# A change to a kernel

A Trainium2 kernel in Tile. Each change is traced through the code before it is run; then its result is given, and at the end why.

## The inputs

From the reference program:

~~~python
D_MODEL = 1024
BATCH = 1
SEQ = 2048
DEPTH = 1
HEAD_DIM = 64
N_MIXERS = 4
GROUP_WIDTH = D_MODEL // N_MIXERS
GROUP_HEADS = GROUP_WIDTH // HEAD_DIM
CHUNK = 128
POOL_WINDOWS = (2, 4, 8, 16)
POOL_GROUPS = len(POOL_WINDOWS)
POOL_GROUP_DIM = GROUP_WIDTH // POOL_GROUPS
WINDOW = 128
SWA_Q_HEADS = GROUP_HEADS
SWA_KV_HEADS = 2
SWA_GROUP = SWA_Q_HEADS // SWA_KV_HEADS
SB_HEADS = GROUP_HEADS
SB_BLOCK = 128
N_BUCKETS = 32
MAX_DISTANCE = 128
D_FF = ((8 * D_MODEL // 3 + 255) // 256) * 256
EPS = 1e-6
IN_SIZES = (GROUP_WIDTH, GROUP_WIDTH, GROUP_WIDTH,
            GROUP_WIDTH, SWA_KV_HEADS * HEAD_DIM, SWA_KV_HEADS * HEAD_DIM,
            GROUP_WIDTH, GROUP_WIDTH, GROUP_WIDTH)
D_IN = sum(IN_SIZES)
kernel_name = "hybrid_parallel_headgroup_trunk"
_first_inputs = setup_inputs
_narrow_inputs = setup_inputs
~~~

The reference program's inputs, by name, type and shape:

~~~text
x: float32 [1, 2048, 1024]
w_in: float32 [1, 1024, 2048]
w_out: float32 [1, 1024, 1024]
sgu_w: float32 [1, 4, 128, 128]
sgu_b: float32 [1, 4, 128]
pool_w: float32 [1, 4, 64, 64]
pool_scale: float32 [1, 256]
swa_sinks: float32 [1, 4]
rel_bias: float32 [32, 4]
mix_out_gain: float32 [1, 1024]
norm_mix: float32 [1, 1024]
norm_ffn: float32 [1, 1024]
w_gate_up: float32 [1, 1024, 5632]
w_down: float32 [1, 2816, 1024]
norm_final: float32 [1024]
~~~

## The kernel

This version passes the check below.

~~~python
import math
from contextlib import ExitStack
import numpy as np
import concourse.bass as bass
import concourse.tile as tile
from concourse import mybir
F32 = mybir.dt.float32
F32R = mybir.dt.float32r
AF = mybir.ActivationFunctionType
ALU = mybir.AluOpType
PSUM = bass.MemoryType.PSUM
P = 128
T = 2048
D = 1024
KT = D // P
DFF = 2816
NF = DFF // P
HD = 64
CH = 512
NCH = T // CH
NB = T // P
SUB = 256
NS = T // SUB
EPS = 1e-6
NEG = -1e30
TCKW = dict(schedule_with_timeline_sim=True)
GELU_C = 2.0 * math.sqrt(2.0 / math.pi)
A_U, A_V, B_IN, C_Q, C_K, C_V, D_Q, D_K, D_V = 0, 256, 512, 768, 1024, 1152, 1280, 1536, 1792
def _t5_bucket(dist):
    df = np.maximum(dist, 1).astype(np.float32)
    large = 16 + (np.log(df / np.float32(16)) / np.float32(math.log(8.0)) * np.float32(16)).astype(np.int32)
    return np.where(dist < 16, dist, np.minimum(large, 31))
def _constants():
    c = {}
    c["ident"] = np.eye(P, dtype=np.float32)
    c["ones"] = np.ones((P, P), np.float32)
    c["stack"] = np.concatenate([np.eye(HD, dtype=np.float32)] * 2, 0)
    j = np.arange(384)
    dist = 255 - j
    inside = (dist >= 0) & (dist < P)
    b = _t5_bucket(np.clip(dist, 0, P - 1))
    oh = np.zeros((32, 384), np.float32)
    oh[b[inside], j[inside]] = 1.0
    c["onehot"] = oh
    c["outside"] = np.where(inside, 0.0, NEG).astype(np.float32)[None, :]
    win = np.array([2, 4, 8, 16])
    inv = np.zeros((P, 2), np.float32)
    head = np.zeros((P, 2, 16), np.float32)
    for g in range(4):
        rows = slice((g % 2) * HD, (g % 2) * HD + HD)
        inv[rows, g // 2] = 1.0 / win[g]
        head[rows, g // 2] = 1.0 / np.minimum(np.arange(16) + 1, win[g])
    c["inv"] = inv
    c["head"] = head
    return c
def _layout(inputs):
    f = {k: np.asarray(v, dtype=np.asarray(v).dtype) for k, v in inputs.items()}
    a = {}
    x = f["x"][0]
    a["x"] = x
    a["xT"] = x.T
    w = f["w_in"][0].reshape(KT, P, 2048).transpose(1, 0, 2)
    def cols(*ranges):
        return np.concatenate([w[:, :, lo:lo + n] for lo, n in ranges], 2)
    cm = [cols((o, P)) for o in (D_K, D_Q, B_IN, B_IN + P, D_K + P, D_Q + P, C_K, C_Q, C_Q + P)]
    a["w_cm"] = np.stack(cm, 0)
    a["w_v"] = cols((D_V, 256), (C_V, P))
    a["w_a"] = cols((A_U, 512))
    a["w_out"] = f["w_out"][0]
    gu = f["w_gate_up"][0].reshape(KT, P, 2, NF, P)
    a["w_gu"] = gu.transpose(3, 1, 2, 0, 4)
    a["w_down"] = f["w_down"][0]
    for n in ("norm_mix", "mix_out_gain"):
        a[n] = f[n][0].reshape(KT, P).T
    a["norm_ffn"] = f["norm_ffn"]
    a["norm_final"] = f["norm_final"][None, :]
    a["sgu_wT"] = f["sgu_w"][0].transpose(2, 0, 1)
    a["sgu_bT"] = f["sgu_b"][0].T
    a["pool_w"] = f["pool_w"][0]
    a["pool_scale"] = f["pool_scale"]
    a["swa_sinks"] = f["swa_sinks"]
    a["rel_bias"] = f["rel_bias"]
    for n, v in _constants().items():
        a["c_" + n] = v
    return {n: np.ascontiguousarray(v) for n, v in a.items()}
TB = 1024
NT = TB // P
KS = NCH + 1
ON_G = [(7, 1), (7, 3)]
MIX = 0.5
LEAD = 3
EARLY = False
def build(nc, tc, A):
    with ExitStack() as top:
        _build(nc, tc, A, top)
def _build(nc, tc, A, top):
    V, S, G = nc.vector, nc.scalar, nc.gpsimd
    def load(out, in_):
        nc.sync.dma_start(out, in_)
    const = top.enter_context(tc.tile_pool(name="const", bufs=1))
    dram = top.enter_context(tc.tile_pool(name="dram", bufs=1, space=bass.MemoryType.DRAM))
    yd = [dram.tile([SUB, D], F32, name=f"yd{s}") for s in range(NS)]
    vd = [dram.tile([CH, 256], F32, name=f"vd{c}") for c in range(NCH)]
    x2d = [dram.tile([CH, D], F32, name=f"x2d{c}") for c in range(NCH)]
    hn = [dram.tile([P, D], F32, name=f"hn{i}") for i in range(NB)]
    biasd = dram.tile([4, P, 384], F32, name="biasd")
    cd = [dram.tile([3, P, SUB], F32, name=f"cd{s}") for s in range(NS)]
    rbcd = [dram.tile([P, SUB], F32, name=f"rbcd{s}") for s in range(NS)]
    gmix = const.tile([P, KT], F32, name="gmix")
    load(gmix, A["norm_mix"])
    mhalf = const.tile([P, 16], F32, name="mhalf")
    G.memset(mhalf, -0.5)
    ident = const.tile([P, P], F32, name="ident")
    ones = const.tile([P, P], F32, name="ones")
    def rstd(out, ss, n, pool):
        k = ss.shape[-1]
        t = pool.tile([P, k], F32, name="rs_t", tag=f"rs{k}", bufs=2)
        V.tensor_scalar(t, ss, 1.0 / n, EPS, op0=ALU.mult, op1=ALU.add)
        G.tensor_tensor(out, t, mhalf[:, :k], op=ALU.pow)
    def normed(pool, x, g, out):
        ss = pool.tile([P, 1], F32, name="fss", tag="fss", bufs=2)
        S.activation(out, x, AF.Square, accum_out=ss)
        r = pool.tile([P, 1], F32, name="fr", tag="fr", bufs=2)
        rstd(r, ss, D, pool)
        V.scalar_tensor_tensor(out, x, r, g, op0=ALU.mult, op1=ALU.mult)
    psum = top.enter_context(tc.tile_pool(name="psum", bufs=2, space=PSUM))
    rx = const.tile([P, NB], F32, name="rx")
    with ExitStack() as ph1:
        c1 = ph1.enter_context(tc.tile_pool(name="c1", bufs=1, side="left"))
        sb = ph1.enter_context(tc.tile_pool(name="sb", bufs=2, side="left"))
        stack = c1.tile([P, HD], F32, name="stack")
        tfix = [c1.tile([P, CH + 1], F32, name=f"tfix{i}") for i in range(2)]
        for t in tfix:
            G.memset(t[:, CH:CH + 1], 1.0)
        tcount = [0]
        kstack = [c1.tile([P, KS, CH], F32R, name=f"kstack{h}") for h in range(2)]
        vstack = c1.tile([P, NB, 2, P], F32R, name="vstack")
        spare = []
        def raw_tile(shape, name):
            if spare and name == "wraw":
                tag, n = spare.pop(0)
                return sb.tile(shape, F32, name=name, tag=tag, bufs=n)
            return pp.tile(shape, F32, name=name, tag="raw", bufs=3)
        def stats(s):
            ss = pp.tile([P, 2], F32, name="ss")
            for i in range(2):
                b = 2 * s + i
                xt = raw_tile([P, D], "xt")
                load(xt, A["x"][b * P:(b + 1) * P, :])
                S.activation(xt, xt, AF.Square, accum_out=ss[:, i:i + 1])
            r = rx[:, 2 * s:2 * s + 2]
            rstd(r, ss, D, pp)
            bc = psum.tile([P, CH], F32, name="bc", tag="ms", bufs=1)
            for i in range(2):
                dg = pp.tile([P, P], F32, name="dg", tag="k1")
                V.tensor_scalar(dg, ident, rx[:, 2 * s + i:2 * s + i + 1], None, op0=ALU.mult)
                nc.tensor.matmul(bc[:, i * P:(i + 1) * P], ones, dg, start=True, stop=True)
            rbc = pp.tile([P, SUB], F32, name="rbc", tag="rbc", bufs=2)
            S.copy(rbc, bc[:, :SUB])
            load(rbcd[s], rbc)
            return rbc
        def stored_stats(s):
            rbc = pp.tile([P, SUB], F32, name="rbc", tag="rbc", bufs=2)
            load(rbc, rbcd[s])
            return rbc
        def make_h(s, on_v=()):
            tok = slice(s * SUB, (s + 1) * SUB)
            out = []
            for q in range(2):
                xr = raw_tile([P, 4, SUB], "xr")
                load(xr, A["xT"][q * CH:(q + 1) * CH, tok].rearrange("(k p) t -> p k t", p=P))
                h = pp.tile([P, 4, 2, SUB], F32R, name="h", tag="h", bufs=4)
                S.copy(h[:, :, 0], xr)
                (V if q in on_v else G).tensor_tensor(h[:, :, 1], xr, h[:, :, 0].bitcast(F32), op=ALU.subtract)
                out.append(h)
            return out
        def split_w(src, name, tag="w", bufs=4, eng=G, k0=0, step=KT):
            _, kt, n = src.shape
            w = (fa if tag == "wv" else pp).tile([P, 2, kt, n], F32R, name=name, tag=tag, bufs=bufs)
            per = min(kt, D // n, step)
            for k in range(0, kt, per):
                raw = raw_tile([P, per, n], "wraw")
                load(raw, src[:, k:k + per])
                g = gmix[:, k0 + k:k0 + k + per].rearrange("p (k o) -> p k o", o=1).broadcast_to([P, per, n])
                V.tensor_tensor(raw, raw, g, op=ALU.mult)
                S.copy(w[:, 0, k:k + per], raw)
                eng.tensor_tensor(w[:, 1, k:k + per], raw, w[:, 0, k:k + per].bitcast(F32), op=ALU.subtract)
            return w
        banks = ["mm", "mm", "z", "z", "tr", "tr"]
        def bank_of():
            return psum.tile([P, CH], F32, name="ps", tag=banks.pop(0) if banks else "mm")
        def proj_cm(h, w):
            ps = bank_of()
            o = ps[:, :SUB]
            for k in range(KT):
                hk = h[k // 4][:, k % 4]
                nc.tensor.matmul(o, w[:, 0, k], hk[:, 0], start=k == 0, stop=False)
                nc.tensor.matmul(o, w[:, 0, k], hk[:, 1], start=False, stop=False)
                nc.tensor.matmul(o, w[:, 1, k], hk[:, 0], start=False, stop=k == KT - 1)
            return o
        def proj_tm(h, w, n, i):
            ps = bank_of()
            o = ps[:, :n]
            t = slice(i * P, (i + 1) * P)
            for k in range(KT):
                hk = h[k // 4][:, k % 4, :, t]
                nc.tensor.matmul(o, hk[:, 0], w(k, 0), start=k == 0, stop=False)
                nc.tensor.matmul(o, hk[:, 0], w(k, 1), start=False, stop=False)
                nc.tensor.matmul(o, hk[:, 1], w(k, 0), start=False, stop=k == KT - 1)
            return o
        def scaled(ps, rbc):
            t = pp.tile([P, SUB], F32, name="sc", tag="k1")
            V.tensor_tensor(t, ps, rbc, op=ALU.mult)
            return t
        def dup_q(t, outs, cols):
            for h in range(2):
                q = outs[h]
                r = slice(h * HD, h * HD + HD)
                o = slice((1 - h) * HD, (1 - h) * HD + HD)
                S.copy(q[r, 0, cols], t[r])
                V.tensor_tensor(q[r, 1, cols], t[r], q[r, 0, cols].bitcast(F32), op=ALU.subtract)
                S.copy(q[o, :, cols], q[r, :, cols].bitcast(F32))
        def stack_k(t, outs):
            for h in range(2):
                r = slice(h * HD, h * HD + HD)
                o = slice((1 - h) * HD, (1 - h) * HD + HD)
                S.copy(outs[h][r], t[r])
                V.tensor_tensor(outs[h][o], t[r], outs[h][r].bitcast(F32), op=ALU.subtract)
        def put_v(b, src, scale=1.0):
            src = src.rearrange("p (h d) -> p h d", h=2)
            S.activation(vstack[:, b, :, 0:HD], src, AF.Copy, scale=scale)
            V.scalar_tensor_tensor(vstack[:, b, :, HD:P], src, scale, vstack[:, b, :, 0:HD].bitcast(F32),
                                   op0=ALU.mult, op1=ALU.subtract)
        def stick(c, pair, q):
            ysb = sb.tile([P, 4, 2, HD], F32, name="ysb", tag="ysb", bufs=1)
            acc = [None, None]
            carry = [[1.0] * 4 for _ in range(2)]
            def weights(h, j, i, out):
                n = P * (i + 1) if j == c else CH
                c0 = CH - n
                z = psum.tile([P, CH], F32, name="z", tag="z")
                qs = slice(i * P, (i + 1) * P)
                ks = kstack[h][:, (pair * NCH + j) % KS, :n]
                nc.tensor.matmul(z[:, :n], q[h][:, 0, qs], ks, start=True, stop=False)
                nc.tensor.matmul(z[:, :n], q[h][:, 1, qs], ks, start=False, stop=True)
                t = tfix[tcount[0] % 2]
                tcount[0] += 1
                S.activation(t[:, c0:CH], z[:, :n], AF.Sigmoid, scale=-0.125)
                spare_q = pair == 1 and c == NCH - 1 and i == 3
                w = sb.tile([P, CH], F32, name="s", tag="dq" if spare_q else "s", bufs=4 if spare_q else 6)
                S.activation(w[:, c0:], z[:, :n], AF.Sigmoid, scale=0.125)
                if j == c:
                    for tl, fill in ((t, 1.0), (w, 0.0)):
                        G.affine_select(out=tl[:, CH - P:CH], in_=tl[:, CH - P:CH], pattern=[[-1, P]],
                                        compare_op=ALU.is_gt, fill=fill, base=0, channel_multiplier=1)
                pr = sb.tile([P, CH + 1], F32, name="pr", tag="pr", bufs=2)
                V.tensor_tensor_scan(pr[:, c0:][:, ::-1], t[:, c0:][:, ::-1], t[:, c0:][:, ::-1],
                                     carry[h][i], op0=ALU.mult, op1=ALU.bypass)
                if j > 0:
                    carry[h][i] = sb.tile([P, 1], F32, name="cr", tag="cr", bufs=12)
                    S.copy(carry[h][i], pr[:, c0:c0 + 1])
                (G if (4 * pair + c, i) in ON_G else V).tensor_tensor(w[:, c0:], w[:, c0:], pr[:, c0 + 1:], op=ALU.mult)
                out.append(w)
            def turn(h, j, kb, wq):
                lo = kb if j == c else 0
                r = slice(lo * P, CH)
                tr = psum.tile([P, CH], F32, name="tr", tag="tr")
                for i in range(lo, 4):
                    col = (3 - i + kb) * P if j == c else kb * P
                    nc.tensor.transpose(tr[:, i * P:(i + 1) * P], wq[i][:, col:col + P], ident)
                wt = sb.tile([P, 2, CH], F32R, name="wt", tag="wt", bufs=2)
                S.copy(wt[:, 0, r], tr[:, r])
                V.tensor_tensor(wt[:, 1, r], tr[:, r], wt[:, 0, r].bitcast(F32), op=ALU.subtract)
                return h, j, kb, r, wt
            def values(h, j, kb, r, wt):
                vs = vstack[:, 4 * j + kb, h, :]
                first = j == c and kb == 0
                if first:
                    acc[h] = psum.tile([P, CH], F32, name="acc", tag="acc", bufs=1)
                nc.tensor.matmul(acc[h][:, r], vs, wt[:, 0, r], start=first, stop=False)
                nc.tensor.matmul(acc[h][:, r], vs, wt[:, 1, r], start=False, stop=j == 0 and kb == 3)
                if j == 0 and kb == 3:
                    finish(h)
            def finish(h):
                accs = sb.tile([P, CH], F32, name="accs", tag="accs", bufs=1)
                S.copy(accs, acc[h])
                yp = psum.tile([P, CH], F32, name="yp", tag="acc", bufs=1)
                for i in range(4):
                    nc.tensor.matmul(yp[:, i * HD:(i + 1) * HD], accs[:, i * P:(i + 1) * P], stack,
                                     start=True, stop=True)
                S.copy(ysb[:, :, h, :], yp[:, :4 * HD].rearrange("p (i d) -> p i d", d=HD))
            groups = [(h, j) for h in range(2) for j in range(c, -1, -1)]
            prev, late = None, None
            for g in groups + [None]:
                wq = []
                for i in range(4):
                    if g:
                        weights(*g, i, wq)
                        yield 0.45
                    if prev:
                        now = turn(*prev[0], i, prev[1])
                        yield 0.45
                        if late:
                            values(*late)
                            yield 0.45
                        late = now
                prev = (g, wq)
            values(*late)
            col = 768 + pair * P
            for i in range(2):
                load(yd[2 * c + i][:, col:col + P].rearrange("(b p) d -> p b d", p=P),
                     ysb[:, 2 * i:2 * i + 2].rearrange("p b h d -> p b (h d)"))
        def store_y(s, lo, hi, tile_):
            load(yd[s][:, lo:hi].rearrange("(b p) d -> p b d", p=P), tile_)
        def make_bias():
            work = raw_tile([P, D], "bwork")
            oh, rb, lh, om = work[:32, :384], work[:32, 896:900], work[:32, 768:896], work[:, 384:768]
            load(rb, A["rel_bias"])
            load(oh, A["c_onehot"])
            load(om, A["c_outside"].broadcast_to([P, 384]))
            for h in range(4):
                V.tensor_copy(lh, rb[:, h:h + 1].broadcast_to([32, P]))
                bp = psum.tile([P, CH], F32, name="bp", tag="ms", bufs=1)
                nc.tensor.matmul(bp[:, :384], lh, oh, start=True, stop=True)
                bs = raw_tile([P, 384], "bs")
                V.tensor_tensor(bs, bp[:, :384], om, op=ALU.add)
                load(biasd[h], bs)
        def mixer_c():
            sinks = fa.tile([P, 4], F32, name="sinks", bufs=1)
            load(sinks, A["swa_sinks"].broadcast_to([P, 4]))
            block = fa.tile([P, 24 * 256], F32, name="block", tag="wv", bufs=1)
            bias = block[:, 0:4 * 256].rearrange("p (h k) -> p h k", h=4)
            lgs = [block[:, (4 + 8 * i) * 256:(12 + 8 * i) * 256].rearrange("p (i h k) -> p i h k", i=2, h=4)
                   for i in range(2)]
            block_et = block[:, 20 * 256:22 * 256].rearrange("p (h k) -> p h k", h=2)
            block_cv = block[:, 22 * 256:22 * 256 + 3 * P].rearrange("p (b d) -> p b d", b=3)
            ck = fa.tile([P, 2, P + SUB], F32R, name="ck", tag="v", bufs=1)
            for h in range(4):
                flat = biasd[h].rearrange("p j -> (p j)")
                load(bias[:, h, :], flat[127:127 + P * 383].rearrange("(p j) -> p j", j=383)[:, :256])
            def bank(name):
                tag, n = {"z": (("mm", 2), ("z", 2)), "trc": (("ms", 1), ("tr", 2)),
                          "o": (("mm", 2), ("acc", 1))}[name][len(att)]
                return psum.tile([P, CH], F32, name=name, tag=tag, bufs=n)
            def both_halves(rows):
                n, w = rows.shape
                return rows.rearrange("(o d) t -> o d t", o=1).broadcast_to([2, n, w])
            last_ck = [ck]
            def keys(s):
                prev = last_ck[0]
                ck = att[0].tile([P, 2, P + SUB], F32R, name="ck", tag="ck") if att else prev
                last_ck[0] = ck
                if s > 0:
                    V.tensor_copy(ck[:, :, 0:P], prev[:, :, SUB:].bitcast(F32))
                kr = (att or [fa])[0].tile([P, 2, SUB], F32, name="kr", tag="ga")
                for g in range(2):
                    load(kr[:, g], both_halves(cd[s][0, g * HD:(g + 1) * HD, :]))
                S.copy(ck[:, :, P:], kr)
                V.tensor_tensor(ck[HD:, :, P:], kr[HD:], ck[HD:, :, P:].bitcast(F32), op=ALU.subtract)
                return ck
            def queries(s, g):
                pool = (att or [fa])[0]
                qr = pool.tile([P, 2, SUB], F32, name="qr", tag="ga")
                for hd in range(2):
                    load(qr[:, hd], both_halves(cd[s][1 + g, hd * HD:(hd + 1) * HD, :]))
                if att:
                    q = pool.tile([P, 2, 2, SUB], F32R, name="cq", tag="gb")
                    S.copy(q[:, :, 0], qr)
                    G.tensor_tensor(q[:, :, 1], qr, q[:, :, 0].bitcast(F32), op=ALU.subtract)
                    return [q[:, hd] for hd in range(2)]
                q = []
                for hd in range(2):
                    q.append(pool.tile([P, 2, SUB], F32R, name="cq", tag="gb"))
                    S.copy(q[hd][:, 0], qr[:, hd])
                    G.tensor_tensor(q[hd][:, 1], qr[:, hd], q[hd][:, 0].bitcast(F32), op=ALU.subtract)
                return q
            def swa(s):
                ck = keys(s)
                lg = lgs[s % 2]
                for g in range(2):
                    q = queries(s, g)
                    for i in range(2):
                        lo = P if s == 0 and i == 0 else 0
                        z = bank("z")
                        zv = z.rearrange("p (h k) -> p h k", h=2)
                        for hd in range(2):
                            for u in range(2):
                                nc.tensor.matmul(zv[:, hd, lo:], q[hd][:, u, i * P:(i + 1) * P],
                                                 ck[:, g, i * P + lo:i * P + 256], start=u == 0, stop=u == 1)
                        V.scalar_tensor_tensor(lg[:, i, 2 * g:2 * g + 2, lo:], zv[:, :, lo:], 0.125,
                                               bias[:, 2 * g:2 * g + 2, lo:], op0=ALU.mult, op1=ALU.add)
                        if lo:
                            V.memset(lg[:, i, 2 * g:2 * g + 2, :lo], NEG)
                        yield 0.5
                yield 0.0
                cv, ets = block_cv, [block_et] * 4
                if att:
                    cv = att[0].tile([P, 3, P], F32, name="cv", tag="cv")
                    ets = [att[0].tile([P, 2, 256], F32, name="et", tag="et") for _ in range(4)]
                if s > 0:
                    load(cv[:, 0, :], vd[(s - 1) // 2][(1 - s % 2) * SUB + P:(1 - s % 2) * SUB + 2 * P, P:])
                load(cv[:, 1:3, :], vd[s // 2][(s % 2) * SUB:(s % 2 + 1) * SUB, P:].rearrange("(b p) d -> p b d", p=P))
                nm = fa.tile([P, 2, 4], F32, name="nm", tag="nm")
                V.tensor_reduce(nm, lg, axis=mybir.AxisListType.X, op=ALU.max)
                sk = sinks.rearrange("p (o h) -> p o h", o=1).broadcast_to([P, 2, 4])
                V.tensor_tensor(nm, nm, sk, op=ALU.max)
                es = fa.tile([P, 2, 4], F32, name="es", tag="es")
                V.tensor_tensor(es, sk, nm, op=ALU.subtract)
                V.tensor_scalar(nm, nm, -1.0, None, op0=ALU.mult)
                S.activation(es, es, AF.Exp)
                su = fa.tile([P, 2, 4], F32, name="su", tag="su")
                for i in range(2):
                    for hd in range(4):
                        S.activation(lg[:, i, hd, :], lg[:, i, hd, :], AF.Exp, bias=nm[:, i, hd:hd + 1],
                                     accum_out=su[:, i, hd:hd + 1])
                V.tensor_tensor(su, su, es, op=ALU.add)
                V.reciprocal(su, su)
                for i in range(2):
                    b = 2 * s + i
                    blocks = [1] if b == 0 else [0, 1]
                    r = slice(blocks[0] * P, 256)
                    o = bank("o")
                    for g in range(2):
                        tr = bank("trc")
                        et = ets[2 * i + g]
                        trv = tr.rearrange("p (h k) -> p h k", h=2)
                        for hd in range(2):
                            for u in blocks:
                                nc.tensor.transpose(trv[:, hd, u * P:(u + 1) * P],
                                                    lg[:, i, 2 * g + hd, u * P:(u + 1) * P], ident)
                        S.copy(et[:, :, r], trv[:, :, r])
                        yield 0.45
                        for hd in range(2):
                            for u in blocks:
                                nc.tensor.matmul(o[:, (2 * g + hd) * HD:(2 * g + hd + 1) * HD],
                                                 et[:, hd, u * P:(u + 1) * P], cv[:, i + u, g * HD:(g + 1) * HD],
                                                 start=u == blocks[0], stop=u == 1)
                        yield 0.45
                    ob = o[:, :256].rearrange("p (h d) -> p h d", h=4)
                    sb_ = su[:, i, :].rearrange("p (h o) -> p h o", o=1).broadcast_to([P, 4, HD])
                    V.tensor_tensor(lg[:, i, 0].rearrange("p (h d) -> p h d", h=4), ob, sb_, op=ALU.mult)
                store_y(s, 512, 768, lg[:, :, 0])
            return swa
        def mixer_a():
            sgw = pp.tile([P, 4, P], F32, name="sgw", tag="cw", bufs=1)
            load(sgw, A["sgu_wT"])
            G.affine_select(out=sgw, in_=sgw, pattern=[[0, 4], [1, P]], compare_op=ALU.is_ge, fill=0.0, base=0,
                            channel_multiplier=-1)
            sgb = pp.tile([P, 4], F32, name="sgb", bufs=1)
            load(sgb, A["sgu_bT"])
            def gelu(ps, r):
                xs = fa.tile([P, 512], F32, name="xs", tag="ga")
                S.activation(xs, ps, AF.Copy, scale=r)
                q = fa.tile([P, 512], F32, name="gq", tag="gb")
                S.activation(q, ps, AF.Square, scale=r)
                V.tensor_scalar(q, q, 0.044715, 1.0, op0=ALU.mult, op1=ALU.add)
                V.tensor_tensor(q, q, xs, op=ALU.mult)
                S.activation(q, q, AF.Sigmoid, scale=GELU_C)
                G.tensor_tensor(q, q, xs, op=ALU.mult)
                return q
            def sgu(s, h, w):
                u = pp.tile([P, 2, 256], F32, name="u", tag="u", bufs=1)
                v = fa.tile([P, 2, 256], F32, name="v", tag="v", bufs=1)
                for i in range(2):
                    ps = proj_tm(h, w, 512, i)
                    yield 5.2
                    g = gelu(ps, rx[:, 2 * s + i:2 * s + i + 1])
                    V.tensor_copy(u[:, i, :], g[:, 0:256])
                    gv = g[:, 256:].rearrange("p (h d) -> p h d", h=4)
                    mu = pp.tile([P, 4], F32, name="mu", tag="mu")
                    V.tensor_reduce(mu, gv, axis=mybir.AxisListType.X, op=ALU.add)
                    V.tensor_scalar(mu, mu, -1.0 / HD, None, op0=ALU.mult)
                    mb = mu.rearrange("p (h o) -> p h o", o=1).broadcast_to([P, 4, HD])
                    V.tensor_tensor(gv, gv, mb, op=ALU.add)
                    sq = pp.tile([P, 256], F32, name="sq", tag="k1")
                    G.tensor_tensor(sq, g[:, 256:], g[:, 256:], op=ALU.mult)
                    vs = pp.tile([P, 4], F32, name="vs", tag="vs")
                    V.tensor_reduce(vs, sq.rearrange("p (h d) -> p h d", h=4), axis=mybir.AxisListType.X, op=ALU.add)
                    rv = pp.tile([P, 4], F32, name="rv", tag="rv")
                    rstd(rv, vs, HD, pp)
                    rb = rv.rearrange("p (h o) -> p h o", o=1).broadcast_to([P, 4, HD])
                    V.tensor_tensor(v[:, i, :].rearrange("p (h d) -> p h d", h=4), gv, rb, op=ALU.mult)
                yield 0.0
                for hd in range(4):
                    r = slice(hd * HD, (hd + 1) * HD)
                    m = psum.tile([P, CH], F32, name="m", tag="ms", bufs=1)
                    mv = m[:, :P].rearrange("p (i d) -> p i d", i=2)
                    nc.tensor.matmul(mv, sgw[:, hd, :], v[:, :, r], start=True, stop=True)
                    V.scalar_tensor_tensor(u[:, :, r], mv, sgb[:, hd:hd + 1], u[:, :, r], op0=ALU.add, op1=ALU.mult)
                store_y(s, 0, 256, u)
            return sgu
        def mixer_b():
            cw = pp.tile([P, 4, P], F32, name="cw", tag="cw", bufs=1)
            poolw, pscale = cw[:, 0:2], cw[:, 2:4]
            V.memset(poolw, 0.0)
            for g in range(4):
                r = slice((g % 2) * HD, (g % 2) * HD + HD)
                load(poolw[r, g // 2, r], A["pool_w"][g])
            load(pscale.rearrange("p t d -> p (t d)"), A["pool_scale"].broadcast_to([P, 256]))
            pinv = pp.tile([P, 2], F32, name="pinv", bufs=1)
            load(pinv, A["c_inv"])
            phead = pp.tile([P, 2, 16], F32, name="phead", bufs=1)
            load(phead, A["c_head"])
            hist = [pp.tile([P, 16], F32, name=f"hist{t}", bufs=1) for t in range(2)]
            for t in range(2):
                V.memset(hist[t], 0.0)
            def pool(s, h, ws, rbc):
                yb = pp.tile([P, 2, 256], F32, name="yb", tag="u", bufs=1)
                W = SUB + 16
                for t in range(2):
                    ps = proj_cm(h, ws[t])
                    yield 2.6
                    xs = fa.tile([P, W], F32, name="pxs", tag="ga")
                    V.tensor_copy(xs[:, 0:16], hist[t])
                    V.tensor_tensor(xs[:, 16:], ps, rbc, op=ALU.mult)
                    if s < NS - 1:
                        V.tensor_copy(hist[t], xs[:, SUB:])
                    cur = xs
                    sums = []
                    for step in ([1, 2] if t == 0 else [1, 2, 4, 8]):
                        nx = fa.tile([P, W], F32, name="pnx", tag="v" if step == 4 else "gb", bufs=1 if step == 4 else 2)
                        lo = 2 * step - 1
                        V.tensor_tensor(nx[:, lo:], cur[:, lo:], cur[:, lo - step:W - step], op=ALU.add)
                        sums.append(nx)
                        cur = nx
                    pl = pp.tile([P, SUB], F32, name="pl", tag="k1")
                    for half, sm in ((0, sums[-2]), (1, sums[-1])):
                        r = slice(half * HD, half * HD + HD)
                        V.scalar_tensor_tensor(pl[r], sm[r, 16:], pinv[r, t:t + 1], xs[r, 16:],
                                               op0=ALU.mult, op1=ALU.subtract)
                        if s == 0:
                            V.tensor_tensor(pl[r, :16], sm[r, 16:32], phead[r, t, :], op=ALU.mult)
                            V.tensor_tensor(pl[r, :16], pl[r, :16], xs[r, 16:32], op=ALU.subtract)
                    o = psum.tile([P, CH], F32, name="po", tag="ms", bufs=1)
                    for i in range(2):
                        nc.tensor.matmul(o[:, i * P:(i + 1) * P], pl[:, i * P:(i + 1) * P], poolw[:, t, :],
                                         start=True, stop=True)
                    sc = pscale[:, t].rearrange("p (o d) -> p o d", o=1).broadcast_to([P, 2, P])
                    V.tensor_tensor(yb[:, :, t * P:(t + 1) * P], o[:, :SUB].rearrange("p (i d) -> p i d", i=2), sc,
                                    op=ALU.mult)
                store_y(s, 256, 512, yb)
            return pool
        def load_wo():
            gout = ring.tile([P, KT], F32, name="gout", bufs=1)
            load(gout, A["mix_out_gain"])
            for k in range(KT):
                raw = ring.tile([P, D], F32, name="oraw", tag="raw", bufs=2)
                load(raw, A["w_out"][k * P:(k + 1) * P, :])
                w = ring.tile([P, 2, D], F32R, name="wo", tag="w")
                S.activation(w[:, 0], raw, AF.Copy, scale=gout[:, k:k + 1])
                V.scalar_tensor_tensor(w[:, 1], raw, gout[:, k:k + 1], w[:, 0].bitcast(F32),
                                       op0=ALU.mult, op1=ALU.subtract)
                wo.append(w)
                yield
        def split_T(src, dst, banks):
            for half in range(2):
                tag, n = banks[half]
                tr = psum.tile([P, CH], F32, name="ytr", tag=tag, bufs=n)
                for k in range(4):
                    kk = half * 4 + k
                    nc.tensor.transpose(tr[:, k * P:(k + 1) * P], src[:, kk * P:(kk + 1) * P], ident)
                trv = tr.rearrange("p (k t) -> p k t", k=4)
                S.copy(dst[half][:, :, 0, :], trv)
                V.tensor_tensor(dst[half][:, :, 1, :], trv, dst[half][:, :, 0, :].bitcast(F32), op=ALU.subtract)
        def fill_h(x, hT, i, b, banks):
            load(x, hn[b])
            split_T(x, halves(hT, i), banks)
        def halves(hT, i):
            return [hT[:, half * 4:half * 4 + 4, :, i * P:(i + 1) * P] for half in range(2)]
        def out_proj(op, wo, gffn):
            def prepare(b):
                y = op.tile([P, D], F32, name="y", tag="y")
                load(y, yd[b // 2][(b % 2) * P:(b % 2 + 1) * P, :])
                xr = op.tile([P, D], F32, name="xres", tag="xres")
                load(xr, A["x"][b * P:(b + 1) * P, :])
                ss = op.tile([P, 4], F32, name="oss", tag="oss")
                for m in range(4):
                    junk = fa.tile([P, 256], F32, name="junk", tag="vt", bufs=1)
                    S.activation(junk, y[:, m * 256:(m + 1) * 256], AF.Square, accum_out=ss[:, m:m + 1])
                r = op.tile([P, 4], F32, name="orr", tag="orr")
                rstd(r, ss, 256, op)
                for m in range(4):
                    V.tensor_scalar(y[:, m * 256:(m + 1) * 256], y[:, m * 256:(m + 1) * 256], r[:, m:m + 1], None,
                                    op0=ALU.mult)
                yT = [op.tile([P, 4, 2, P], F32R, name="yT", tag="yT", bufs=3) for _ in range(2)]
                split_T(y, yT, (("ms", 1), ("ms", 1)))
                return y, xr, yT
            def finish(b, y, xr):
                load(x2d[b // 4][(b % 4) * P:(b % 4 + 1) * P, :], xr)
                if b < TB // P:
                    normed(op, xr, gffn, y)
                    load(hn[b], y)
            yield -NS
            ready = prepare(0)
            for b in range(NB):
                y, xr, yT = ready
                if b + 1 < NB:
                    if (b + 1) % 2 == 0:
                        yield (b + 1) // 2 - NS
                    ready = prepare(b + 1)
                    yield 0.9
                for half in range(2):
                    cs = slice(half * CH, (half + 1) * CH)
                    ps = psum.tile([P, CH], F32, name="ops", tag="mm")
                    for k in range(KT):
                        yk = yT[k // 4][:, k % 4]
                        nc.tensor.matmul(ps, yk[:, 0, :], wo[k][:, 0, cs], start=k == 0, stop=False)
                        nc.tensor.matmul(ps, yk[:, 0, :], wo[k][:, 1, cs], start=False, stop=False)
                        nc.tensor.matmul(ps, yk[:, 1, :], wo[k][:, 0, cs], start=False, stop=k == KT - 1)
                    V.tensor_tensor(xr[:, cs], ps, xr[:, cs], op=ALU.add)
                    yield 5.5
                finish(b, y, xr)
        def new_q():
            return [sb.tile([P, 2, CH], F32R, name="dq", tag="dq", bufs=4) for _ in range(2)]
        def merge(main, fill, ratio):
            due = 0.0
            for cost in main:
                due += cost * ratio
                while due > 0:
                    got = next(fill, None)
                    if got is None:
                        due = -1e9
                    else:
                        due -= got
        def tokens(s):
            return slice(s * SUB, (s + 1) * SUB), slice((s % 2) * SUB, (s % 2 + 1) * SUB)
        fps = ExitStack()
        fas = ExitStack()
        fa = fas.enter_context(tc.tile_pool(name="feeda", bufs=2, side="right", reuse_waits="tile"))
        pp = fps.enter_context(tc.tile_pool(name="feed", bufs=2, side="right", reuse_waits="tile"))
        q, vts = {}, {}
        done, alone, projected = [0], [0], [0]
        att = []
        def attend(swa):
            late = iter(())
            for s in range(NS):
                while projected[0] <= s:
                    yield 0.1
                now = swa(s)
                for cost in now:
                    yield cost
                    if cost == 0.0:
                        break
                yield from late
                done[0] = s
                late = now
            yield from late
            done[0] = NS
        def keys_queries(n, s, h, rbc, w_k, w_q):
            half = slice((s % 2) * SUB, (s % 2 + 1) * SUB)
            stack_k(scaled(proj_cm(h, w_k), rbc), [k[:, n % KS, half] for k in kstack])
            yield 2.6
            dup_q(scaled(proj_cm(h, w_q), rbc), q[n], half)
            yield 2.6
        def feed():
            yield ("chunk", 0)
            spare.extend([("dq", 4)] * 4 + [("wt", 2)] * 2)
            hs = {0: make_h(0, (1,))}
            w_k = split_w(A["w_cm"][0], "w_k", eng=V, step=4)
            w_q = split_w(A["w_cm"][1], "w_q", eng=V)
            load(ident, A["c_ident"])
            load(ones, A["c_ones"])
            rbcs = {0: stats(0)}
            w_v = split_w(A["w_v"], "w_v", "wv", 1)
            w_b = [split_w(A["w_cm"][2 + t], f"w_b{t}", eng=V) for t in range(2)]
            spare.clear()
            load(stack, A["c_stack"])
            q[0] = new_q()
            pool = mixer_b()
            for s in range(NS):
                c = s // 2
                half = slice((s % 2) * SUB, (s % 2 + 1) * SUB)
                if s % 2 == 0 and c > 0:
                    yield ("chunk", c)
                    q[c] = new_q()
                hs[(s + 1) % NS] = make_h((s + 1) % NS)
                yield 0.5
                h = hs.pop(s) if s else hs.pop(0)
                rbc = rbcs.pop(s)
                yield from keys_queries(c, s, h, rbc, w_k, w_q)
                if s + 1 < NS:
                    rbcs[s + 1] = stats(s + 1)
                if s == NS - 1:
                    w_k1 = split_w(A["w_cm"][4], "w_k")
                    w_q1 = split_w(A["w_cm"][5], "w_q")
                vt = fa.tile([P, 2, 256], F32, name="vt", tag="vt", bufs=1)
                for i in range(2):
                    ps = proj_tm(h, lambda k, u: w_v[:, u, k], 384, i)
                    r = rx[:, 2 * s + i:2 * s + i + 1]
                    put_v(2 * s + i, ps[:, 0:P], r)
                    S.activation(vt[:, i, :], ps[:, P:], AF.Copy, scale=r)
                    yield 3.9
                load(vd[c][half, :].rearrange("(b p) d -> p b d", p=P), vt)
                if s == NS - 1:
                    w_a = [split_w(A["w_a"][:, 0:6], "w_a", "wv", 1)]
                yield from pool(s, h, w_b, rbc)
                if s == 3:
                    make_bias()
            w_a.append(split_w(A["w_a"][:, 6:8], "w_a", k0=6))
            w_c = [split_w(A["w_cm"][6], "w_c")]
            sgu = mixer_a()
            def wa(k, u):
                return w_a[k // 6][:, u, k % 6]
            def load_v(c):
                vts[c] = fa.tile([P, 4, P], F32, name="vt", tag="vt", bufs=1)
                load(vts[c], vd[c][:, 0:P].rearrange("(b p) d -> p b d", p=P))
            late = [iter(())]
            def gate(s):
                now = sgu(s, hs[s], wa)
                for cost in now:
                    yield cost
                    if cost == 0.0:
                        break
                yield from late[0]
                late[0] = now
            yield ("chunk", NCH)
            q[NCH] = new_q()
            hs[1] = make_h(1)
            yield 0.5
            load_v(0)
            yield from keys_queries(NCH, 0, hs[0], stored_stats(0), w_k1, w_q1)
            yield from keys_queries(NCH, 1, hs[1], stored_stats(1), w_k1, w_q1)
            for s in range(2):
                yield from gate(s)
                hs.pop(s)
                hs[s + 2] = make_h(s + 2)
                yield 0.5
            for s in (2, 3):
                yield from gate(s)
            for c in range(1, NCH):
                yield ("chunk", NCH + c)
                q[NCH + c] = new_q()
                load_v(c)
                for s in (2 * c, 2 * c + 1):
                    yield from keys_queries(NCH + c, s, hs.pop(s), stored_stats(s), w_k1, w_q1)
                    n = (s + 2) % NS
                    hs[n] = make_h(n)
                    yield 0.5
                if c + 1 < NCH:
                    for s in (2 * c + 2, 2 * c + 3):
                        yield from gate(s)
            yield from late[0]
            yield ("chunk", 2 * NCH)
            w_c += [split_w(A["w_cm"][6 + g], "w_c") for g in (1, 2)]
            sw.append(attend(mixer_c()))
            for s in range(NS):
                h = hs.pop(s)
                rbc = stored_stats(s)
                for g in range(3):
                    if g < 2:
                        st = pp.tile([P, g + 1, SUB], F32, name="st", tag=("k1", "u")[g], bufs=2 - g)
                    V.tensor_tensor(st[:, max(g - 1, 0)], proj_cm(h, w_c[g]), rbc, op=ALU.mult)
                    yield 2.6
                    if g != 1:
                        load(cd[s][g - g // 2:g + 1].rearrange("g p t -> p g t"), st)
                    for _ in range({4: 3, 5: 3, 6: 3}.get(s, 0) if not alone[0] else 0):
                        cost = next(sw[0])
                        if cost:
                            yield cost
                projected[0] = s + 1
                if s + 2 < NS:
                    hs[s + 2] = make_h(s + 2)
                    yield 0.5
        sw = []
        source = feed()
        reached = [0]
        def upto(limit):
            while reached[0] < limit:
                got = next(source, None)
                if got is None:
                    return
                if isinstance(got, tuple):
                    reached[0] = got[1]
                else:
                    yield got
        ratios = (38 / 10.8, 38 / 21.6, 38 / 32.4, 52 / 43.2, 31 / 10.8, 31 / 21.6, 1.0, 1.0)
        for n in range(2 * NCH):
            c, pair = n % NCH, n // NCH
            for _ in upto(n + 1):
                pass
            if pair:
                for i in range(4):
                    put_v(4 * c + i, vts[c][:, i, :])
            merge(stick(c, pair, q[n]), upto(n + 2 if n < 6 else 99), ratios[n])
        ph1.close()
        alone[0] = 1
        ring = top.enter_context(tc.tile_pool(name="ring", bufs=8, side="left", reuse_waits="tile"))
        deep = ExitStack()
        wo = []
        rows = load_wo()
        if EARLY:
            for _ in rows:
                pass
        for _ in upto(99):
            next(rows, None)
            for _ in range(LEAD):
                next(sw[0])
        for _ in rows:
            pass
        fps.close()
        att.append(deep.enter_context(tc.tile_pool(name="attend", bufs=2, side="left", reuse_waits="tile")))
        with tc.tile_pool(name="ph3", bufs=2, side="right", reuse_waits="tile") as p3:
            gf = att[0].tile([P, D], F32, name="gf", bufs=1)
            load(gf, A["norm_ffn"].broadcast_to([P, D]))
            hT = None
            todo = list(range(NT))
            def attended(cost):
                while cost > 0:
                    got = next(sw[0], None)
                    if got is None:
                        return False
                    cost -= got
                return True
            for cost in out_proj(p3, wo, gf):
                if cost < 0.0:
                    need = int(cost) + NS + 1
                    while done[0] < need:
                        next(sw[0], None)
                    continue
                if hT is None and not attended(cost * MIX):
                    deep.close()
                    fh = top.enter_context(tc.tile_pool(name="fh", bufs=1, side="left", reuse_waits="tile"))
                    hT = fh.tile([P, KT, 2, TB], F32R, name="hT", tag="hT")
                    gffn = fh.tile([P, D], F32, name="gffn", tag="g")
                    load(gffn, A["norm_ffn"].broadcast_to([P, D]))
                    hx = fa.tile([P, 6, D], F32, name="hx", tag="wv", bufs=1)
                elif hT is not None and todo and cost > 1:
                    i = todo.pop(0)
                    fill_h(hx[:, i % 6], hT, i, i, (("z", 2), ("z", 2)))
            for i in todo:
                fill_h(hx[:, i % 6], hT, i, i, (("z", 2), ("z", 2)))
        fas.close()
    with ExitStack() as ph4:
        fp = ph4.enter_context(tc.tile_pool(name="fp", bufs=2, side="right", reuse_waits="tile"))
        def fsplit(src):
            raw = ring.tile([P, D], F32, name="fraw", tag="raw", bufs=2)
            load(raw, src)
            w = ring.tile([P, 2, D], F32R, name="fw", tag="w")
            S.copy(w[:, 0], raw)
            G.tensor_tensor(w[:, 1], raw, w[:, 0].bitcast(F32), op=ALU.subtract)
            return w
        def row_rstd(x):
            ss = fp.tile([P, 2], F32, name="fss", tag="fss")
            junk = fp.tile([P, CH], F32, name="junk", tag="sg")
            for half in range(2):
                S.activation(junk, x[:, half * CH:(half + 1) * CH], AF.Square, accum_out=ss[:, half:half + 1])
            V.tensor_tensor(ss[:, 0:1], ss[:, 0:1], ss[:, 1:2], op=ALU.add)
            r = fp.tile([P, 1], F32, name="fr", tag="fr")
            rstd(r, ss[:, 0:1], D, fp)
            return r
        def next_x(i):
            b = NT + i
            rows = x2d[b // 4][(b % 4) * P:(b % 4 + 1) * P, :]
            x = fp.tile([P, D], F32, name="h2", tag="h2")
            load(x, rows)
            r = row_rstd(x)
            V.scalar_tensor_tensor(x, x, r, gffn, op0=ALU.mult, op1=ALU.mult)
            load(hn[b], x)
        for blk in range(T // TB):
            xa = []
            acts = []
            for f in range(NF):
                ws = [fsplit(A["w_gu"][f, :, u].rearrange("p k m -> p (k m)")) for u in range(2)]
                pss = [[psum.tile([P, CH], F32, name="gu", tag=("mm", "z")[u]) for _ in range(2)] for u in range(2)]
                def gate_up(u, ns):
                    for k in range(KT):
                        sl = slice(k * P, (k + 1) * P)
                        for wi, hi in ((0, 0), (0, 1), (1, 0)):
                            for n in ns:
                                nc.tensor.matmul(pss[u][n], ws[u][:, wi, sl], hT[:, k, hi, n * CH:(n + 1) * CH],
                                                 start=k == 0 and wi == 0 and hi == 0, stop=k == KT - 1 and wi == 1)
                if f == 0 or f == NF - 1 and blk == 0:
                    for n in range(2):
                        for u in range(2):
                            gate_up(u, (n,))
                else:
                    for u in range(2):
                        gate_up(u, (0, 1))
                if f == 0:
                    for b in range(blk * NT, (blk + 1) * NT):
                        x = fp.tile([P, D], F32, name="xa", tag="xa", bufs=NT)
                        load(x, x2d[b // 4][(b % 4) * P:(b % 4 + 1) * P, :])
                        xa.append(x)
                if blk == 0 and 0 < f <= NT:
                    next_x(f - 1)
                a = [fp.tile([P, 2, CH], F32R, name="act", tag="act", bufs=5) for _ in range(2)]
                for n in range(2):
                    sg = fp.tile([P, CH], F32, name="sg", tag="sg")
                    S.activation(sg, pss[0][n], AF.Sigmoid)
                    V.tensor_tensor(sg, pss[0][n], sg, op=ALU.mult)
                    V.tensor_tensor(sg, pss[1][n], sg, op=ALU.mult)
                    S.copy(a[n][:, 0], sg)
                    V.tensor_tensor(a[n][:, 1], sg, a[n][:, 0].bitcast(F32), op=ALU.subtract)
                acts.append((a, fsplit(A["w_down"][f * P:(f + 1) * P, :])))
                if len(acts) == 2 or f == NF - 1:
                    for i in range(NT):
                        t = slice((i % 4) * P, (i % 4 + 1) * P)
                        for n in range(2):
                            cs = slice(n * CH, (n + 1) * CH)
                            ps = psum.tile([P, CH], F32, name="dn", tag="tr")
                            m = [(a[i // 4][:, ai, t], w[:, wi, cs]) for a, w in acts
                                 for ai, wi in ((0, 0), (0, 1), (1, 0))]
                            for j, (l, r) in enumerate(m):
                                nc.tensor.matmul(ps, l, r, start=j == 0, stop=j == len(m) - 1)
                            V.tensor_tensor(xa[i][:, cs], ps, xa[i][:, cs], op=ALU.add)
                        if f == NF - 1 and blk == 0:
                            x = fp.tile([P, D], F32, name="h2", tag="h2")
                            fill_h(x, hT, i, NT + i, (("acc", 1), ("ms", 1)))
                    acts = []
            if blk == 0:
                gfin = fh.tile([P, D], F32, name="gfin", tag="g")
                load(gfin, A["norm_final"].broadcast_to([P, D]))
            for i in range(NT):
                r = row_rstd(xa[i])
                V.scalar_tensor_tensor(xa[i], xa[i], r, gfin, op0=ALU.mult, op1=ALU.mult)
                load(A["out"][blk * TB + i * P:blk * TB + (i + 1) * P, :], xa[i])
def kernel(**inputs):
    import concourse.bacc as bacc
    from concourse.bass_utils import run_bass_kernel_spmd
    arrays = _layout(inputs)
    nc = bacc.Bacc("TRN2", target_bir_lowering=False, num_devices=1)
    A = {n: nc.dram_tensor("in_" + n, v.shape, mybir.dt.from_np(v.dtype), kind="ExternalInput").ap()
         for n, v in arrays.items()}
    A["out"] = nc.dram_tensor("out_0", (T, D), F32, kind="ExternalOutput").ap()
    with tile.TileContext(nc, **TCKW) as tc:
        build(nc, tc, A)
    r = run_bass_kernel_spmd(nc, [{"in_" + n: v for n, v in arrays.items()}], core_ids=[0])
    return r.results[0]["out_0"].reshape(1, T, D)
~~~

## The check

Each version is built for the chip and then run in the instruction-level simulator with its race detector on. The run must end, and the outputs must be finite and agree with the reference within bounds. A version can fail by a data race, a semaphore race, a deadlock, NaN or inf, wrong values, a read of memory that it has not written, or a refusal by the build. The simulator fills memory that was never written with NaN and refuses most reads of bytes that still belong to an earlier tile. Tile gives a tile its slot at its first write; tiles of one tag take their slots in the order in which the code first writes them, while other ready work may be reordered; a deadlock over slots is found when the kernel is built. The race detector takes semaphore waits and drains, with what follows from them, as order. Queue order serves between TensorE's matmuls and transposes, except in the row-tile case below; on another engine it does not order a compute instruction's write after an earlier compute instruction's read, whatever the distance. It also counts as data races, when nothing orders them, two engines on one PSUM bank and 32-partition quadrant, reads included; two matmuls from different row tiles of one tiling mode into one bank and quadrant; and two Pool instructions in which different Q7 cores both read or both write the same 16 partitions, the cores being counted from each operand's start partition. A wait on an engine's compute instruction covers its earlier compute instructions. Most reads of SBUF or PSUM bytes last written under another tensor's name are refused, padding included.

## Change 1, to the kernel above

~~~diff
--- before.py
+++ after.py
@@ -87,7 +87,8 @@
 NT = TB // P
 KS = NCH + 1
 ON_G = [(7, 1), (7, 3)]
-MIX = 0.5
+WAIT = 1
+MIX = 0.35
 LEAD = 3
 EARLY = False
 def build(nc, tc, A):
@@ -562,8 +563,7 @@
                 trv = tr.rearrange("p (k t) -> p k t", k=4)
                 S.copy(dst[half][:, :, 0, :], trv)
                 V.tensor_tensor(dst[half][:, :, 1, :], trv, dst[half][:, :, 0, :].bitcast(F32), op=ALU.subtract)
-        def fill_h(x, hT, i, b, banks):
-            load(x, hn[b])
+        def fill_h(x, hT, i, banks):
             split_T(x, halves(hT, i), banks)
         def halves(hT, i):
             return [hT[:, half * 4:half * 4 + 4, :, i * P:(i + 1) * P] for half in range(2)]
@@ -811,6 +811,10 @@
                         return False
                     cost -= got
                 return True
+            def filled(i):
+                fill_h(hx[:, i % 6], hT, i, (("z", 2), ("z", 2)))
+                if i + 6 < NT:
+                    load(hx[:, i], hn[i + 6])
             for cost in out_proj(p3, wo, gf):
                 if cost < 0.0:
                     need = int(cost) + NS + 1
@@ -824,11 +828,15 @@
                     gffn = fh.tile([P, D], F32, name="gffn", tag="g")
                     load(gffn, A["norm_ffn"].broadcast_to([P, D]))
                     hx = fa.tile([P, 6, D], F32, name="hx", tag="wv", bufs=1)
+                    for i in range(6):
+                        load(hx[:, i], hn[i])
+                    wait = WAIT
                 elif hT is not None and todo and cost > 1:
-                    i = todo.pop(0)
-                    fill_h(hx[:, i % 6], hT, i, i, (("z", 2), ("z", 2)))
-            for i in todo:
-                fill_h(hx[:, i % 6], hT, i, i, (("z", 2), ("z", 2)))
+                    wait -= 1
+                    if wait < 0:
+                        filled(todo.pop(0))
+            while todo:
+                filled(todo.pop(0))
         fas.close()
     with ExitStack() as ph4:
         fp = ph4.enter_context(tc.tile_pool(name="fp", bufs=2, side="right", reuse_waits="tile"))
@@ -905,7 +913,8 @@
                             V.tensor_tensor(xa[i][:, cs], ps, xa[i][:, cs], op=ALU.add)
                         if f == NF - 1 and blk == 0:
                             x = fp.tile([P, D], F32, name="h2", tag="h2")
-                            fill_h(x, hT, i, NT + i, (("acc", 1), ("ms", 1)))
+                            load(x, hn[NT + i])
+                            fill_h(x, hT, i, (("acc", 1), ("ms", 1)))
                     acts = []
             if blk == 0:
                 gfin = fh.tile([P, D], F32, name="gfin", tag="g")
~~~

### Trace

Step 1. Hunks in order.
- Constants: `WAIT = 1` is new and `MIX` goes from 0.5 to 0.35. This alters how many `next(sw[0])` calls each `out_proj` yield makes.
- `fill_h` loses `load(x, hn[b])` and its `b` argument. It now only runs `split_T` (tags passed by the caller, writes into hT).
- New `filled(i)`: fills from `hx[:, i % 6]`, then for i + 6 < 8 loads `hn[i + 6]` into `hx[:, i]`.
- At the switch: six loads `hx[:, i] <- hn[i]`, i = 0..5, and `wait = WAIT`. The `elif` counts one yield down, and the tail becomes a `while`.
- Phase 4: the load is made explicit before `fill_h`, on tile tag "h2".

Step 2. Phase 4 hunk. `load(x, hn[NT + i])` followed by `fill_h(x, hT, i, ...)` is the old pair written out. Source, index and banks ("acc", "ms") are unchanged. `hn[8..15]` come from `next_x`, run at f = 1..8 of blk 0, before f = 21. Nothing new here.

Step 3. Slot indexing of hx. `filled(0)` reads slot 0 and then loads hn[6] into slot 0. `filled(1)` does the same for slot 1 with hn[7]. `filled(2..5)` read slots 2..5 with no reload. `filled(6)` reads slot 0 (hn[6]) and `filled(7)` reads slot 1 (hn[7]). Each block meets its own data, and Tile orders the reload behind the transposes that read the slot. The indexing is correct.

Step 4. Who writes hn before these loads? Only `finish(b)` in `out_proj` stores `hn[b]` for b < 8, and it is traced after the second-half `yield 5.5` of block b. The old code loaded hn[i] one at a time. The new code loads hn[0..5] at the switch in one go. Question: has `finish(5)` been traced when `attended` first returns False? The generators have to be counted.

Step 5. Calls of `sw[0]`. One `swa(s)` yields 0.5 four times, then 0.0, then 0.45 eight times: 13 calls. `attend` puts the late half of s-1 after the first half of s. The numbered calls are:
- S0 1-5
- S1 6-10, late0 11-18
- S2 19-23, late1 24-31
- S3 32-36, late2 37-44
- S4 45-49, late3 50-57
- S5 58-62, late4 63-70
- S6 71-75, late5 76-83
- S7 84-88, late6 89-96
- late7 97-104

The 0.0 calls are 5, 10, 23, 36, 49, 62, 75, 88. Call 105 ends the generator.

Step 6. Calls made before phase 3. For n = 6, stick with c = 2 has 6 groups, so 71 yields of 0.45 = 31.95 at ratio 1.0. The feed starts just after chunk 7: two blocks of 2.6 + 2.6 + 0.5 give 11.4. Chunk 8 follows, s=0 brings 19.7, s=1 brings 28.0, and s=2 gives 30.6 and 33.2. It stops after s=2, g=1.

For n = 7, c = 3: 95 yields = 42.75. Running sums:
- s=2 rest: 3.1
- s=3: 11.4
- s=4: three 2.6, nine sw calls (1-9, costs 0.5 but for one 0.0), then 0.5: 23.7
- s=5: calls 10-18, costs 0.0 and eight 0.45: 7.8 + 3.6 + 0.5, giving 35.6
- s=6 g=0: 38.2, calls 19-21 to 39.7
- s=6 g=1: 42.3, call 22 gives 42.8, at least 42.75, so the merge stops

22 calls have been made.

Step 7. The tail `for _ in upto(99)`. The feed resumes inside the already evaluated `range(3)`: call 23 (0.0, not yielded), then call 24 (0.45, yielded). Next come s=6 g=2 and s=7 g=0,1,2, for five yields in all. `alone[0]` is 1, so no more feed calls. Each yield makes `LEAD` = 3 calls: 15 calls, up to number 39. No call stalls on `projected`, since only S3 is being worked on and projected is at least 6.

Step 8. Phase 3 with MIX = 0.35: each block has `attended(0.315)`, `attended(1.925)`, `attended(1.925)`.
- b=0: 40; 41-45 (1.8 + 0.5); 46-50 (1.5 + 0 + 0.45 = 1.95).
- b=1: 51; 52-56 (2.25); 57-60 (1.95).
- b=2: 61; 62-67; 68-72 (2.35).
- b=3: 73; 74-79 (2.3); 80-84 (2.3).
- b=4: 85; 86-91 (2.35); 92-96 (2.25).
- b=5: 97; 98-102 (2.25); 103, 104 (0.9), then call 105 returns None.

The negative yields ask for done of 1, 2, 3, 4 at b+1 = 0, 2, 4, 6. `done` is already 2, 3, 4 or more and 6 or more there, so they add no calls.

Step 9. The switch therefore falls on the second-half yield of b = 5. `finish(5)` stands after that yield, so only hn[0..4] have stores. The loop `for i in range(6): load(hx[:, i], hn[i])` reaches i = 5 and reads `hn[5]`, whose only store is traced afterwards. Tile derives dependencies from traced order, so the store becomes a later write behind the read. Could `WAIT` help? It delays only `filled`, not the loads. Could a later reload repair slot 5? `filled` reloads slots 0 and 1 only. Nothing closes this one.

Step 10. Margin of the count. The final `attended(1.925)` had 0.9 left to take; no rounding turns that into 1.925. Block 5 would need at least three more calls to survive its last yield.

Step 11. The reloads of hn[6] and hn[7]. After the switch, the next yields over 1 are b=6 half 0 (wait becomes 0) and half 1 (wait -1, so `filled(0)`). That loads hn[6] before `finish(6)` is traced, which is again a read ahead of its only store. b=7 half 0 then runs `filled(1)`, loading hn[7] before `finish(7)`. Two further premature reads of the same kind.

Step 12. Weighing. The first fault is the load of `hn[5]`, a DRAM tile not written by any earlier instruction, certain on every schedule. hn[6] and hn[7] follow it. Left unrefused, NaN would spread through hT into the outputs, but the read itself is met first. The forecast is a refused read of unwritten memory; the residual doubt is whether it shows up as NaN or as a build refusal.

Verdict before the run: it reads memory that it has not written, or goes out of bounds (chance of passing: 5 in 100).

### Result

The version produced NaN or inf.

~~~text
NonfiniteError: hn5_81 has 131072 nan elements, 100%
~~~

## Trying a fix

Step 9 found this fault, and step 11 its two followers. The message's `hn5_81` is the DRAM tile `hn[5]`, and its 131072 NaN elements are all 128 × 1024, so no store preceded the read. A repair must hold each load until `finish` has traced that block's store, for `hn[6]` and `hn[7]` too.

~~~diff
--- before.py
+++ after.py
@@ -591,4 +591,5 @@
                     normed(op, xr, gffn, y)
                     load(hn[b], y)
+                    stored[0] = b + 1
             yield -NS
             ready = prepare(0)
@@ -812,8 +813,13 @@
                     cost -= got
                 return True
+            stored, loaded = [0], [0]
+            def fetch():
+                while loaded[0] < min(stored[0], NT - len(todo) + 6):
+                    i = loaded[0]
+                    load(hx[:, i % 6], hn[i])
+                    loaded[0] = i + 1
             def filled(i):
                 fill_h(hx[:, i % 6], hT, i, (("z", 2), ("z", 2)))
-                if i + 6 < NT:
-                    load(hx[:, i], hn[i + 6])
+                fetch()
             for cost in out_proj(p3, wo, gf):
                 if cost < 0.0:
@@ -829,11 +835,12 @@
                     load(gffn, A["norm_ffn"].broadcast_to([P, D]))
                     hx = fa.tile([P, 6, D], F32, name="hx", tag="wv", bufs=1)
-                    for i in range(6):
-                        load(hx[:, i], hn[i])
+                    fetch()
                     wait = WAIT
                 elif hT is not None and todo and cost > 1:
+                    fetch()
                     wait -= 1
                     if wait < 0:
                         filled(todo.pop(0))
+            fetch()
             while todo:
                 filled(todo.pop(0))
~~~

`fetch` loads `hn[0..4]` at the switch, `hn[5]` in block 6, `hn[6]` in block 7 and `hn[7]` in block 8, each after its store. Slot 0 is reloaded after `filled(0)`, slot 1 after `filled(1)`, and every fill finds its load traced earlier. No tile or space is added. The remaining risk is the later switch: `gf` is still read by `finish` after `deep.close()`, though the passing version appears to do the same. Chance of passing: 85 in 100.

The patched version passed the check.

The run confirms that the loads, held back by `stored[0]`, leave nothing unwritten to be read; the patched version was not run on a chip. The patch cures the fault and keeps `MIX = 0.35`, `WAIT` and reading ahead. It gives up the batch of six at the switch: five loads go there. `filled` itself does not test `loaded[0]`, so that each load precedes its fill rests on the call count; a guard belongs there.

## Why change 1 failed

The rule that decides is that Tile takes dependencies from the order in which accesses are traced, so a load traced before the only store to its DRAM tile cannot wait for that store.

Before the change each load stood beside its fill. By count the switch fell at block 4's first 5.5 yield, so the sixth block was read in block 7 and the last in block 8, after their stores. A chip would be harmed as well: it takes whatever HBM holds.

The trace in hindsight. The forecast of a failure and its cause were right; the class named in the verdict, a read of unwritten memory, was not: the read of `hn[5]` was reported as NaN. Step 9 decided it, resting on the call count of steps 5 to 8, which recounts correctly: 22 calls before the tail, 39 before phase 3, exhaustion at block 5's last yield. Step 10's margin also holds. Step 12 left open whether the fault would show as NaN, and NaN is what the run reported. Step 11's two further early reads are correct by the code but were not seen in a run; in the patched version `fetch` holds both behind their stores.

To carry over. When loads from DRAM scratch are batched or moved ahead of their use in interleaved generators, count which stores have been traced at the new load point; a delay on the consumer does not protect the load.
